# Two-layer block with windowed sink attention, HGRN recurrence and spatial gating

A Trainium2 kernel in Tile, and a series of changes to it. Each change is traced through the code, then its result is given.

For each layer and group of three 128-token tiles, the kernel multiplies split-float32 activations by 256-column weight blocks, which `issue_w` streams through two `wh`/`wl` slots and `next_w` hands out in `wlist` order. After each product has been evacuated from PSUM, `tick` resumes three Python generators once each: `lane_c` (attention), `lane_b` (recurrence) and lane X (`setup_a` or `lane_a`). Their results land in `mix`, which `out_proj` multiplies by `w_out` for the pending group, normalises and writes to `x1` or to the outputs. PE instructions keep program order through `tc.manual_schedule`, Tile orders the data dependences and slots, and `acquire`/`release` add scheduling edges so that a reused ring slot is written after its earlier reader.

## The inputs

The reference program's inputs, by name, type and shape:

~~~text
x_prompt: float32 [1, 1024, 1024]
x_sample: float32 [8, 16, 1024]
cache_k: float32 [2, 8, 128, 2, 64]
cache_v: float32 [2, 8, 128, 2, 64]
state_hgrn: float32 [2, 8, 4, 64, 64]
w_in: float32 [2, 1024, 3072]
ln_v_g: float32 [2, 256]
ln_v_b: float32 [2, 256]
w_s: float32 [2, 4, 128, 128]
b_s: float32 [2, 4, 128]
lb_param: float32 [2, 256]
norm_b_g: float32 [2, 64]
sinks: float32 [2, 8]
w_out: float32 [2, 1024, 1024]
ln_g: float32 [2, 1024]
ln_b: float32 [2, 1024]
~~~

## The kernel

This version passes the check below.

~~~python
import numpy as np
from contextlib import ExitStack
import concourse.bass as bass
import concourse.tile as tile
from concourse import mybir
from concourse._compat import with_exitstack
F32 = mybir.dt.float32
F32R = mybir.dt.float32r
BF16 = mybir.dt.bfloat16
U32 = mybir.dt.uint32
AF = mybir.ActivationFunctionType
ALU = mybir.AluOpType
AX = mybir.AxisListType
PSUM = bass.MemoryType.PSUM
DRAM = bass.MemoryType.DRAM
DEPTH = 2
D = 1024
P = 128
CB = 256
ALPHA = float((2 * DEPTH) ** 0.25)
LN_EPS = 1e-5
RMS_EPS = 1e-6
TINY = float(2.0 ** -60)
NWST = 2
WDVE = (3,)
NB1 = 3
NC4 = 3
EVP = 6000
NMM = 2
BST = 3
NAX = 6
GROUPS = ((0, 1, 2), (3, 4, "s"), (5, 6, 7))
SG = 1
LEVELS = (32, 16, 8, 4)
_O = {}
_off = 0
for _n, _w in (("idn", 128), ("bo", 128), ("mAp", 128), ("mAs", 128), ("m4", 128), ("cos", 144), ("sin", 144),
               ("bo2", 2), ("par", 2), ("mh", 8), ("rmp", 128), ("rms", 128)):
    _O[_n] = (_off, _w)
    _off += _w
NCONST = _off
def _constants():
    c = np.zeros((128, NCONST), np.float32)
    def put(n, a):
        o, w = _O[n]
        c[:, o:o + w] = a
    j = np.arange(128)[:, None]
    i = np.arange(128)[None, :]
    put("idn", np.eye(128))
    put("bo", (j // 64 == i // 64))
    put("mAp", (j // 64 == i // 64) & (i // 8 > j // 8))
    put("mAs", (j // 16 == i // 16) & (i // 8 > j // 8))
    put("m4", (j // 8 == i // 8) & (i // 4 > j // 4))
    inv = np.power(500000.0, -np.arange(0, 16, 2) / 16.0).astype(np.float32)
    pos = np.concatenate([512 + np.tile(np.arange(16), 8), np.arange(1024)]).astype(np.float32)
    ang = (pos[:, None] * inv[None, :]).astype(np.float32).astype(np.float64)
    cos, sin = np.cos(ang), np.sin(ang)
    lay = lambda a: a.reshape(9, 128, 16).transpose(1, 0, 2).reshape(128, 144)
    put("cos", lay(np.concatenate([cos, cos], 1)))
    put("sin", lay(np.concatenate([-sin, sin], 1)))
    put("bo2", (j // 64 == np.arange(2)[None]) / 256.0)
    put("par", (j // 16 % 2 == np.arange(2)[None]))
    put("mh", -0.5)
    t = np.arange(128)
    put("rmp", (t % 64 != 0)[None])
    put("rms", (t % 16 != 0)[None])
    return c
@with_exitstack
def body(ctx: ExitStack, tc: tile.TileContext, A, O, cst):
    nc = tc.nc
    act, dve, pool, pe = nc.scalar, nc.vector, nc.gpsimd, nc.tensor
    kp = ctx.enter_context(tc.tile_pool(name="kp", bufs=1))
    sp = ctx.enter_context(tc.tile_pool(name="sp", bufs=1))
    ps_mm = ctx.enter_context(tc.tile_pool(name="ps_mm", bufs=NMM, space=PSUM))
    ps_ax = ctx.enter_context(tc.tile_pool(name="ps_ax", bufs=NAX, space=PSUM))
    dp = ctx.enter_context(tc.tile_pool(name="dp", bufs=1, space=DRAM))
    uid = [0]
    def T(tag, shape, bufs, dt=F32):
        uid[0] += 1
        return sp.tile(shape, dt, tag=tag, bufs=bufs, name=f"{tag}_{uid[0]}")
    def K(name, shape, dt=F32):
        return kp.tile(shape, dt, tag=name, name=name)
    def MM(shape):
        uid[0] += 1
        return ps_mm.tile(shape, F32, tag="mm", name=f"mm_{uid[0]}")
    def AXT(shape):
        uid[0] += 1
        return ps_ax.tile(shape, F32, tag="ax", name=f"ax_{uid[0]}")
    def copy(o, i):
        return act.activation(o, i, AF.Copy)
    rings = {}
    def acquire(tag, bufs, *writers):
        r = rings.setdefault(tag, [0, []])
        r[0] += 1
        k = r[0] - 1 - bufs
        if k >= 0:
            for w in writers:
                tc.add_manual_dep(w.ins, r[1][k].ins.name, mybir.DependencyInfo(
                    mybir.DependencyClass.NoSync, mybir.DependencyReason.SCHED_ONLY), reason="ring order")
    def release(tag, ins, n=1):
        rings[tag][1] += [ins] * n
    def tt(e, o, a, b, op):
        return e.tensor_tensor(o, a, b, op=op)
    def split(hi, lo, src, lo_eng):
        w = copy(hi, src)
        tt(lo_eng, lo, src, hi.bitcast(F32), ALU.subtract)
        return w
    ct = K("ct", [P, NCONST])
    nc.sync.dma_start(ct[:, 0:P], cst[:, 0:P])
    def C(n):
        o, w = _O[n]
        return ct[:, o:o + w]
    idn, bo, m4 = C("idn"), C("bo"), C("m4").bitcast(U32)
    bo2, par, mh = C("bo2"), C("par"), C("mh")
    cosT = C("cos").rearrange("p (t c) -> p t c", c=16)
    sinT = C("sin").rearrange("p (t c) -> p t c", c=16)
    mrow = K("mrow", [1, 320], BF16)
    dve.memset(mrow[:, 0:64], 1.0)
    dve.memset(mrow[:, 64:128], 0.0)
    dve.memset(mrow[:, 128:192], 1.0)
    dve.memset(mrow[:, 192:320], -1e30)
    m_lo, m_hi, m_neg = mrow[:, 0:128], mrow[:, 64:192], mrow[:, 192:320]
    sinkP = K("sinkP", [P, DEPTH, 8])
    nsinkP = K("nsinkP", [P, DEPTH, 8])
    sinkG = K("sinkG", [64, DEPTH, 2])
    sinkS = K("sinkS", [64, DEPTH, 2, 2])
    nsinkS = K("nsinkS", [64, DEPTH, 2, 2])
    lbt = K("lbt", [P, 2, DEPTH])
    lbm, lbe = K("lbm", [P, 2]), K("lbe", [P, 2, DEPTH])
    lbd, lb, lbo = K("lbd", [P, 2]), K("lb", [P, 2]), K("lbo", [P, 2])
    def params():
        nc.sync.dma_start(ct[:, P:], cst[:, P:])
        nc.sync.dma_start(sinkP.rearrange("p l h -> p (l h)"),
                          A["sinks"].rearrange("l h -> (l h)").partition_broadcast(P))
        dve.tensor_scalar(nsinkP, sinkP, -1.0, None, ALU.mult)
        for r in range(4):
            for l in range(DEPTH):
                nc.sync.dma_start(sinkG[r * 16:(r + 1) * 16, l, :].unsqueeze(2),
                                  A["sinks"][l].rearrange("(g r) -> g r", r=4)[:, r:r + 1].partition_broadcast(16))
        for b in range(2):
            dve.tensor_copy(sinkS[:, :, b, :], sinkG)
        dve.tensor_scalar(nsinkS, sinkS, -1.0, None, ALU.mult)
        for l in range(DEPTH):
            nc.sync.dma_start(lbt[:, :, l], A["lb_param"][l].rearrange("(q p) -> p q", p=P))
        tt(dve, lbm, lbt[:, :, 0], lbt[:, :, 1], ALU.max)
        tt(dve, lbe, lbt, lbm.unsqueeze(2).to_broadcast([P, 2, DEPTH]), ALU.subtract)
        act.activation(lbe, lbe, AF.Exp)
        tt(dve, lbd, lbe[:, :, 0], lbe[:, :, 1], ALU.add)
        dve.reciprocal(lbd, lbd)
        tt(dve, lb, lbe[:, :, 1], lbd, ALU.mult)
        dve.tensor_scalar(lbo, lb, -1.0, 1.0, ALU.mult, ALU.add)
    x1 = dp.tile([9 * P, D], F32, tag="x1", name="x1")
    def xrows(l, t):
        if l > 0:
            i = 0 if t == "s" else t + 1
            return x1[i * P:(i + 1) * P, :]
        return A["x_sample"].rearrange("b t d -> (b t) d") if t == "s" else A["x_prompt"][0, t * P:(t + 1) * P, :]
    def yrows(l, t):
        if l + 1 < DEPTH:
            i = 0 if t == "s" else t + 1
            return x1[i * P:(i + 1) * P, :]
        return O["y_sample"].rearrange("b t d -> (b t) d") if t == "s" else O["y_prompt"][0, t * P:(t + 1) * P, :]
    lay = {l: {} for l in range(DEPTH)}
    def setup_out(l):
        d = lay[l]
        for n, k in (("ln_g", "lng"), ("ln_b", "lnb")):
            d[k] = T(k, [P, D], 1)
            nc.sync.dma_start(d[k], A[n][l].partition_broadcast(P))
    def setup_b(l):
        d = lay[l]
        ng = T("ng", [P, 1], 2)
        for h in range(2):
            nc.sync.dma_start(ng[h * 64:(h + 1) * 64, :], A["norm_b_g"][l].unsqueeze(1))
        dve.tensor_scalar(ng, ng, 0.25, None, ALU.mult)
        S = T("S", [P, 2, 64], 2)
        acquire("S", 1, dve.memset(S, 0.0))
        d["ng"], d["S"] = ng, S
    def setup_a(l):
        d = lay[l]
        for n, k in (("ln_v_g", "vg"), ("ln_v_b", "vb")):
            d[k] = T(k, [P, 256], 1)
            nc.sync.dma_start(d[k], A[n][l].partition_broadcast(P))
        bsP, bsS = T("bsP", [P, 4], 2), T("bsS", [P, 4], 2)
        nc.sync.dma_start(bsP, A["b_s"][l].rearrange("g i -> i g"))
        for b in range(8):
            nc.sync.dma_start(bsS[b * 16:(b + 1) * 16, :], A["b_s"][l][:, 0:16].rearrange("g i -> i g"))
        d["bsP"], d["bsS"] = bsP, bsS
        d["raw"] = []
        raw = T("kvt", [P, 4, P], 1)
        acquire("kvt", 1, nc.sync.dma_start(raw, A["w_s"][l].rearrange("g i j -> i g j")))
        yield
        yield
        wsP, wsS = T("wsP", [P, 4, P], 1), T("wsS", [P, 4, P], 1)
        d["wsP"], d["wsS"] = wsP, wsS
        ps = AXT([P, 4, P])
        for g in range(4):
            tr = pe.transpose(ps[:, g, :], raw[:, g, :], idn)
        release("kvt", tr)
        copy(wsP, ps)
        dve.memset(wsP[64:128, :, 0:64], 0.0)
        raw = T("kvt", [P, 4, P], 1)
        acquire("kvt", 1, pool.memset(raw, 0.0))
        for b in range(8):
            s = slice(b * 16, (b + 1) * 16)
            nc.sync.dma_start(raw[s, :, s], A["w_s"][l][:, 0:16, 0:16].rearrange("g i j -> i g j"))
        for _ in range(3):
            yield
        ps = AXT([P, 4, P])
        for g in range(4):
            tr = pe.transpose(ps[:, g, :], raw[:, g, :], idn)
        release("kvt", tr)
        copy(wsS, ps)
    order = [(l, g) for l in range(DEPTH) for g in range(3)]
    IN_COLS = (2304, 1792, 2048, 1024, 768, 1280, 1536, 256, 2560, 2816, 0, 512)
    wlist = []
    for n, (l, g) in enumerate(order):
        for b, c in enumerate(IN_COLS):
            wlist.append((A["w_in"][l], c))
            if b == 5 and n > 0:
                wlist += [(A["w_out"][order[n - 1][0]], cb * CB) for cb in range(4)]
    wlist += [(A["w_out"][order[-1][0]], cb * CB) for cb in range(4)]
    wq = []
    wpos = [0]
    def issue_w():
        if wpos[0] >= len(wlist):
            return
        src, c0 = wlist[wpos[0]]
        wpos[0] += 1
        with tc.high_priority(offset=4000):
            wh, wl = T("wh", [P, 8, CB], 2, F32R), T("wl", [P, 8, CB], 2, F32R)
            for kk in range(4):
                st = T("wst", [P, 2, CB], NWST)
                nc.sync.dma_start(st, src[kk * 256:(kk + 1) * 256, c0:c0 + CB].rearrange("(k p) n -> p k n", p=P))
                split(wh[:, 2 * kk:2 * kk + 2, :], wl[:, 2 * kk:2 * kk + 2, :], st, dve if kk in WDVE else pool)
        wq.append((wh, wl))
    def next_w():
        w = wq.pop(0)
        issue_w()
        return w
    lanes = {"C": [], "B": [], "X": []}
    def step(name):
        lane = lanes[name]
        if lane:
            try:
                next(lane[0])
            except StopIteration:
                lane.pop(0)
                step(name) if name != "X" else None
    def drain(*names):
        while any(lanes[n] for n in names):
            for n in names:
                step(n)
    def tick():
        for n in ("C", "B", "X"):
            for _ in range(rate.get(n, 1)):
                step(n)
    rate = {}
    def prod(out, lh, ll, rh, rl):
        n = 0
        for a, b in ((lh, rh), (ll, rh), (lh, rl)):
            for k in range(8):
                pe.matmul(out, a(k), b(k), start=n == 0, stop=n == 23)
                n += 1
    def tok_major(w, x, tt_, evac):
        ps = MM([P, CB])
        prod(ps, lambda k: x[0][:, k, tt_ * P:(tt_ + 1) * P], lambda k: x[1][:, k, tt_ * P:(tt_ + 1) * P],
             lambda k: w[0][:, k, :], lambda k: w[1][:, k, :])
        with tc.high_priority(offset=EVP):
            evac(ps)
        tick()
    def feat_major(w, x, u, evac):
        ps = MM([P, 384])
        prod(ps, lambda k: w[0][:, k, u * P:(u + 1) * P], lambda k: w[1][:, k, u * P:(u + 1) * P],
             lambda k: x[0][:, k, :], lambda k: x[1][:, k, :])
        with tc.high_priority(offset=EVP):
            evac(ps)
        tick()
    def silu2(ps, n, out=None):
        t = T("tanh", [P, 384], 1)[:, 0:n]
        act.activation(t, ps, AF.Tanh, scale=0.5)
        out = t if out is None else out
        dve.scalar_tensor_tensor(out, t, 1.0, ps, ALU.add, ALU.mult)
        return out
    def rstd(out, var, eps):
        dve.tensor_scalar(out, var, eps, None, ALU.add)
        pool.tensor_tensor(out, out, mh[:, :out.shape[-1]], op=ALU.pow)
    kT = K("kT", [P, 4, 2, P], F32R)
    xh, xl = K("xh", [P, 8, 384], F32R), K("xl", [P, 8, 384], F32R)
    mixh, mixl = K("mixh", [P, 8, 384], F32R), K("mixl", [P, 8, 384], F32R)
    x, mix = (xh, xl), (mixh, mixl)
    def load_x(l, tiles):
        r = []
        for t in tiles:
            xr = T("xrow", [P, D], 3)
            nc.sync.dma_start(xr, xrows(l, t))
            r.append(xr)
        return r
    def build_x(xr, tl):
        for hf in range(2):
            ps = AXT([P, 4, P])
            for k in range(4):
                pe.transpose(ps[:, k, :], xr[:, (4 * hf + k) * P:(4 * hf + k + 1) * P], idn)
            o = (slice(None), slice(4 * hf, 4 * hf + 4), slice(tl * P, (tl + 1) * P))
            split(xh[o], xl[o], ps, dve)
    def rope(l, t, qk):
        ti = 0 if t == "s" else t + 1
        a, b = T("otmp", [P, 10, 16], 1), T("rot", [P, 10, 16], 1)
        cb = cosT[:, ti:ti + 1, :].to_broadcast([P, 10, 16])
        s0 = sinT[:, ti:ti + 1, 0:8].to_broadcast([P, 10, 8])
        s1 = sinT[:, ti:ti + 1, 8:16].to_broadcast([P, 10, 8])
        tt(dve, a, qk[:, :, 0:16], cb, ALU.mult)
        tt(dve, b[:, :, 0:8], qk[:, :, 8:16], s0, ALU.mult)
        tt(dve, b[:, :, 8:16], qk[:, :, 0:8], s1, ALU.mult)
        tt(dve, qk[:, :, 0:16], a, b, ALU.add)
        if t == "s":
            nc.sync.dma_start(O["new_k_sample"][l].rearrange("b t g d -> (b t) g d"), qk[:, 8:10, :])
        elif t == 7:
            nc.sync.dma_start(O["new_k_prompt"][l, 0], qk[:, 8:10, :])
    def qk_split(qk):
        qhl = T("c4", [P, 8, 2, 64], NC4, F32R)
        acquire("c4", NC4, split(qhl[:, :, 0, :], qhl[:, :, 1, :], qk[:, 0:8, :], dve))
        kd = T("kd", [P, 2, 2, 2, 64], 1, F32R)
        acquire("kd", 1, split(kd[:, :, 0], kd[:, :, 1], qk[:, 8:10, :].unsqueeze(2).to_broadcast([P, 2, 2, 64]), dve))
        return qhl, kd
    def k_transpose(kd):
        ps = AXT([P, 4, P])
        for c in range(4):
            tr = pe.transpose(ps[:, c, :], kd[:, c // 2, c % 2].rearrange("p a d -> p (a d)").bitcast(F32), idn)
        release("kd", tr)
        return ps
    def transposes(qhl, kd, slot, smp):
        copy(kT[:, :, slot, :], k_transpose(kd))
        qT = T("qT", [P, 8, P], 1, F32R)
        for hf in range(2):
            ps = AXT([P, 4, P])
            for h in range(4):
                tr = pe.transpose(ps[:, h, :], qhl[:, 4 * hf + h].rearrange("p a d -> p (a d)").bitcast(F32), idn)
            if smp:
                copy(qT.rearrange("p h t -> p (h t)").rearrange("p (b h i) -> p h b i", h=8, i=16)[:, 4 * hf:4 * hf + 4],
                     ps.rearrange("p h (b i) -> p h b i", i=16))
            else:
                copy(qT[:, 4 * hf:4 * hf + 4, :], ps)
        release("c4", tr)
        return qT
    def scores(l, t, g, qT):
        first, so = t == 0, t % 2
        sl = slice(so * P, (so + 1) * P) if first else slice(0, 256)
        m = T("sm", [P, 20], 12)
        mx, nM, rs, es, rc = (m[:, 4 * i:4 * i + 4] for i in range(5))
        pss = []
        for j in range(2):
            ps = AXT([P, 2, 256])
            pss.append(ps)
            for hh in range(2):
                for c in range(2):
                    kk = kT[:, 2 * g + c, so, :] if first else kT[:, 2 * g + c, :, :].rearrange("p s k -> p (s k)")
                    pe.matmul(ps[:, hh, sl], qT[:, 4 * g + 2 * j + hh, :], kk, start=hh + c == 0, stop=False)
            pe.matmul(ps[:, :, so * P + 64:so * P + 128], m_lo, m_neg, start=False, stop=first)
            if not first:
                pe.matmul(ps[:, :, (1 - so) * P:(1 - so) * P + 64], m_hi, m_neg, start=False, stop=True)
            dve.tensor_reduce(mx[:, 2 * j:2 * j + 2], ps[:, :, sl], AX.X, ALU.max)
        gs = slice(4 * g, 4 * g + 4)
        dve.scalar_tensor_tensor(nM, mx, -0.125, nsinkP[:, l, gs], ALU.mult, ALU.min)
        tt(dve, es, sinkP[:, l, gs], nM, ALU.add)
        pt = T("c4", [P, 4, 256], NC4)
        acquire("c4", NC4, *[act.activation(pt[:, h, sl], pss[h // 2][:, h % 2, sl], AF.Exp, bias=nM[:, h:h + 1],
                                            scale=0.125, accum_out=rs[:, h:h + 1]) for h in range(4)])
        act.activation(es, es, AF.Exp)
        tt(dve, es, es, rs, ALU.add)
        dve.reciprocal(rc, es)
        for h in range(4):
            dve.tensor_scalar(pt[:, h, sl], pt[:, h, sl], rc[:, h:h + 1], None, ALU.mult)
        return pt
    def p_transpose(pt, b, last):
        ps = AXT([P, 4, P])
        for h in range(4):
            tr = pe.transpose(ps[:, h, :], pt[:, h, b * P:(b + 1) * P], idn)
        ph, pl = T("php", [P, 4, P], 4, F32R), T("php", [P, 4, P], 4, F32R)
        acquire("php", 4, split(ph, pl, ps, dve))
        acquire("php", 4)
        if last:
            release("c4", tr)
        return ph, pl
    def attend(g, pso, vv, pp, first, last, oT):
        for n in range(2):
            mm = pe.matmul(pso.rearrange("p h t -> p (h t)"), vv[:, g].rearrange("p a d -> p (a d)"),
                           pp[n].rearrange("p h t -> p (h t)"), start=first and n == 0, stop=last and n == 1)
        release("php", mm, 2)
        if not last:
            return
        po = pso.rearrange("p (r two) t -> p r two t", two=2)
        tmp = T("otmp", [P, 2, P], 1)
        copy(tmp[0:64], po[64:128, :, 0, :])
        copy(tmp[64:128], po[0:64, :, 1, :])
        tt(dve, oT[0:64, 2 * g:2 * g + 2, :], po[0:64, :, 0, :], tmp[0:64], ALU.add)
        tt(dve, oT[64:128, 2 * g:2 * g + 2, :], po[64:128, :, 1, :], tmp[64:128], ALU.add)
    def lane_c(l, tiles, qks, vhl, vprev, vraw, oT):
        todo = [(tl, t) for tl, t in enumerate(tiles) if t != "s"]
        nt = len(todo)
        smp = nt < 3
        blocks = []
        for n, (tl, t) in enumerate(todo):
            for g in range(2):
                bs = [(1 - t % 2, vhl[tl - 1] if tl else vprev)] if t else []
                blocks.append((n, tl, t, g, bs + [(t % 2, vhl[tl])]))
        pre = qk_split(qks[todo[0][0]])
        yield
        qT = transposes(*pre, todo[0][1] % 2, False)
        yield
        pts, pps, pso = {}, {}, {}
        sgen = None
        for k in range(2 * len(blocks) + 4):
            u, ph = divmod(k, 2)
            if u >= 2 and u - 2 < len(blocks):
                n, tl, t, g, bs = blocks[u - 2]
                if ph == 0:
                    pso[u - 2] = AXT([P, 4, P])
                if ph < len(bs):
                    attend(g, pso[u - 2], bs[ph][1], pps.pop((u - 2, ph)), ph == 0, ph == len(bs) - 1,
                           oT[:, :, tl * P:(tl + 1) * P])
            if u >= 1 and u - 1 < len(blocks):
                bs = blocks[u - 1][4]
                if ph < len(bs):
                    pps[(u - 1, ph)] = p_transpose(pts[u - 1], bs[ph][0], ph == len(bs) - 1)
            if ph == 0 and u < len(blocks):
                n, tl, t, g, bs = blocks[u]
                pts[u] = scores(l, t, g, qT)
                if g == 0:
                    pre = qk_split(qks[todo[n + 1][0]]) if n + 1 < nt else (qk_split(qks[2]) if smp else None)
            if ph == 1 and u < len(blocks) and blocks[u][3] == 1:
                n = blocks[u][0]
                if n + 1 < nt:
                    qT = transposes(*pre, todo[n + 1][1] % 2, False)
                elif smp:
                    sgen = attn_sample(l, pre, oT[:, :, 2 * P:3 * P], vraw)
                    next(sgen)
            elif sgen is not None:
                next(sgen)
            yield
        if sgen is not None:
            yield from sgen
    def attn_sample(l, pre, oT, vown):
        qT = transposes(*pre, 1, True).rearrange("p h t -> p (h t)")
        ld = {}
        def load_k(bp):
            ckr = T("ckr", [P, 2, 2, 64], 1)
            nc.sync.dma_start(ckr.rearrange("p b g d -> p b (g d)"),
                              A["cache_k"][l, 2 * bp:2 * bp + 2].rearrange("b r g d -> r b (g d)"))
            return ckr
        def load_v(bp):
            cvr = T("cvr", [P, 4, 64], 1)
            nc.sync.dma_start(cvr.rearrange("p (b g) d -> p b (g d)", b=2),
                              A["cache_v"][l, 2 * bp:2 * bp + 2].rearrange("b r g d -> r b (g d)"))
            vnr = T("vnr", [16, 4, 64], 1)
            for b in range(2):
                r0 = (2 * bp + b) * 16
                nc.sync.dma_start(vnr[:, 2 * b:2 * b + 2, :].rearrange("p g d -> p (g d)"), vown[r0:r0 + 16, :])
            return cvr, vnr
        def k_split(ckr, b):
            kdc = T("kd", [P, 2, 2, 2, 64], 1, F32R)
            acquire("kd", 1, split(kdc[:, :, 0], kdc[:, :, 1], ckr[:, b].unsqueeze(2).to_broadcast([P, 2, 2, 64]), dve))
            return kdc
        ckr = load_k(0)
        yield
        psn = AXT([64, 8, 2, 16])
        for b in range(8):
            for g in range(2):
                for c in range(2):
                    pe.matmul(psn[:, b, g, :], qT[:, b * 128 + g * 64:b * 128 + g * 64 + 64],
                              kT[:, 2 * g + c, 1, b * 16:(b + 1) * 16], start=c == 0, stop=c == 1)
        sn = T("sn", [64, 16, 16], 1)
        copy(sn, psn.rearrange("p b g k -> p (b g) k"))
        mxn = T("mxn", [64, 16], 1)
        dve.tensor_reduce(mxn, sn, AX.X, ALU.max)
        kd = k_split(ckr, 0)
        yield
        kTc, pts, pcs, vs = {}, {}, {}, {}
        NB = 4
        for k in range(2 * NB + 6):
            u, ph = divmod(k, 2)
            if ph == 0 and 0 <= u - 3 < NB:
                bp = u - 3
                vc, vn, pc, pw = pcs.pop(bp)
                pso = AXT([P, 4, 64])
                for n in range(4):
                    vv = vc[:, n].rearrange("p a d -> p (a d)")
                    vw = vn[:, n].rearrange("p a d -> p (a d)")
                    for q, (a, b) in enumerate(((vv, pc[:, 0, n]), (vv, pc[:, 1, n]), (vw, pw[:, 0, n]),
                                                (vw, pw[:, 1, n]))):
                        mm = pe.matmul(pso[:, n, :], a, b, start=q == 0, stop=q == 3)
                release("php", mm, 4)
                po = pso.rearrange("p (b g) (r two t) -> p b (g r) two t", b=2, two=2, t=16)
                tmp = T("otmp", [P, 2, 4, 16], 1)
                for b in range(2):
                    bs = slice((2 * bp + b) * 16, (2 * bp + b + 1) * 16)
                    copy(tmp[0:64, b], po[64:128, b, :, 0, :])
                    copy(tmp[64:128, b], po[0:64, b, :, 1, :])
                    tt(dve, oT[0:64, :, bs], po[0:64, b, :, 0, :], tmp[0:64, b], ALU.add)
                    tt(dve, oT[64:128, :, bs], po[64:128, b, :, 1, :], tmp[64:128, b], ALU.add)
            if ph == 0 and 0 <= u - 2 < NB:
                bp = u - 2
                pt = pts.pop(bp)
                psc = AXT([P, 4, 64])
                for n in range(4):
                    pe.transpose(psc[:, n, :], pt[:, n, 0:128], idn[0:64, 0:64])
                psw = AXT([16, 4, 64])
                for n in range(4):
                    tr = pe.transpose(psw[:, n, :], pt[:, n, 128:144], idn[0:64, 0:64])
                release("c4", tr)
                cvr, vnr = vs.pop(bp)
                vc = T("php", [P, 4, 2, 64], 4, F32R)
                acquire("php", 4, split(vc[:, :, 0, :], vc[:, :, 1, :], cvr, dve))
                vn = T("php", [16, 4, 2, 64], 4, F32R)
                acquire("php", 4, split(vn[:, :, 0, :], vn[:, :, 1, :], vnr, dve))
                pc = T("php", [P, 2, 4, 64], 4, F32R)
                acquire("php", 4, split(pc[:, 0], pc[:, 1], psc, dve))
                pw = T("php", [16, 2, 4, 64], 4, F32R)
                acquire("php", 4, split(pw[:, 0], pw[:, 1], psw, dve))
                pcs[bp] = (vc, vn, pc, pw)
            if ph == 0 and 0 <= u - 1 < NB:
                bp = u - 1
                ps = AXT([64, 4, P])
                for b in range(2):
                    for g in range(2):
                        q0 = (2 * bp + b) * 128 + g * 64
                        for c in range(2):
                            mm = pe.matmul(ps[:, 2 * b + g, :], qT[:, q0:q0 + 64], kTc[bp][:, b, 2 * g + c, :],
                                           start=c == 0, stop=c == 1)
                release("c4", mm)
                m = T("sm", [64, 24], 12)
                mx, nM, rs, es, dn, rc = (m[:, 4 * i:4 * i + 4] for i in range(6))
                sk = sinkS[:, l].rearrange("p b g -> p (b g)")
                dve.tensor_reduce(mx, ps, AX.X, ALU.max)
                tt(dve, mx, mx, mxn[:, 4 * bp:4 * bp + 4], ALU.max)
                dve.scalar_tensor_tensor(nM, mx, -0.125, nsinkS[:, l].rearrange("p b g -> p (b g)"), ALU.mult, ALU.min)
                tt(dve, es, sk, nM, ALU.add)
                act.activation(es, es, AF.Exp)
                pt = T("c4", [64, 4, 144], NC4)
                nb = nM.unsqueeze(2)
                w0 = dve.scalar_tensor_tensor(pt[:, :, 0:128], ps, 0.125, nb.to_broadcast([64, 4, 128]), ALU.mult,
                                              ALU.add)
                w1 = dve.scalar_tensor_tensor(pt[:, :, 128:144], sn[:, 4 * bp:4 * bp + 4, :], 0.125,
                                              nb.to_broadcast([64, 4, 16]), ALU.mult, ALU.add)
                acquire("c4", NC4, w0, w1)
                act.activation(pt, pt, AF.Exp)
                dve.tensor_reduce(rs, pt, AX.X, ALU.add)
                tt(dve, dn, rs, es, ALU.add)
                dve.reciprocal(rc, dn)
                tt(dve, pt, pt, rc.unsqueeze(2).to_broadcast([64, 4, 144]), ALU.mult)
                pts[bp] = pt
                vs[bp] = load_v(bp)
            if u < NB:
                if ph == 0:
                    kTc[u] = T("c4", [P, 2, 4, P], NC4, F32R)
                wr = copy(kTc[u][:, ph], k_transpose(kd))
                if ph == 0:
                    acquire("c4", NC4, wr)
                    kd = k_split(ckr, 1)
                    if u + 1 < NB:
                        ckr = load_k(u + 1)
                elif u + 1 < NB:
                    kd = k_split(ckr, 0)
            yield
    def blk(a, s):
        return a.rearrange("p c (n s) -> p c n s", s=s)
    def dv(a, dl, base=0):
        o = {1: 256, 2: 448, 3: 576}[dl] - base
        return a[:, o:o + 64 * (4 - dl)].rearrange("p (c n s) -> p c n s", c=2, s=4 - dl)
    def hpre(t, tl, q2, kk, G):
        sl = slice(tl * P, (tl + 1) * P)
        smp = t == "s"
        levels = LEVELS[2:] if smp else LEVELS
        nl = len(levels)
        CH = 16 if smp else 64
        Gt, qt, kt = G[:, :, sl], q2[:, :, sl], kk[:, :, sl]
        X, F = T("X", [P, 4, 2, P], 1), T("F", [P, 640], 1)
        QG, D0 = (T(k, [P, 2, P], 1) for k in ("EG", "D0"))
        KD = F[:, 0:256].rearrange("p (c t) -> p c t", c=2)
        gl = blk(Gt, CH)[:, :, :, CH - 1:CH]
        tt(dve, F[:, 0:256].rearrange("p (c n s) -> p c n s", c=2, s=CH), gl.to_broadcast([P, 2, P // CH, CH]),
           blk(Gt, CH), ALU.subtract)
        g4, q4, k4 = blk(Gt, 4), blk(qt, 4), blk(kt, 4)
        for dl in (1, 2, 3):
            tt(dve, dv(F, dl), g4[:, :, :, dl:], g4[:, :, :, 0:4 - dl], ALU.subtract)
        act.activation(F, F, AF.Exp)
        act.activation(QG, Gt, AF.Exp)
        EG = T("egl", [P, 2, P // CH], 2)
        dve.tensor_copy(EG, blk(QG, CH)[:, :, :, CH - 1])
        xw = []
        for li, s in enumerate(levels):
            gv, xv = blk(Gt, 2 * s), blk(X[:, li], 2 * s)
            M = gv[:, :, :, s - 1:s].to_broadcast([P, 2, P // (2 * s), s])
            xw.append(tt(dve, xv[:, :, :, 0:s], M, gv[:, :, :, 0:s], ALU.subtract))
            xw.append(tt(dve, xv[:, :, :, s:], gv[:, :, :, s:], M, ALU.subtract))
        acquire("X", 1, *xw)
        act.activation(X[:, 0:nl], X[:, 0:nl], AF.Exp)
        tt(pool, KD, kt, KD, ALU.mult)
        for li, s in enumerate(levels):
            xv = blk(X[:, li], 2 * s)
            tt(pool, xv[:, :, :, 0:s], xv[:, :, :, 0:s], blk(kt, 2 * s)[:, :, :, 0:s], ALU.mult)
            tt(dve, xv[:, :, :, s:], xv[:, :, :, s:], blk(qt, 2 * s)[:, :, :, s:], ALU.mult)
        tt(pool, D0, qt, kt, ALU.mult)
        for dl in (1, 2, 3):
            tt(pool, dv(F, dl), dv(F, dl), k4[:, :, :, 0:4 - dl], ALU.mult)
            tt(dve, dv(F, dl), dv(F, dl), q4[:, :, :, dl:], ALU.mult)
        tt(pool, QG, qt, QG, ALU.mult)
        return X, F, D0, EG, QG, KD
    def lane_b(l, tiles, q2, kk, G, zb, vts):
        d = lay[l]
        hs = [(h, slice((h % 2) * 64, (h % 2) * 64 + 64), h // 2) for h in range(4)]
        pre = hpre(tiles[0], 0, q2, kk, G)
        fin = None
        yield
        for tl, t in enumerate(tiles):
            X, F, D0, EG, QG, KD = pre
            smp = t == "s"
            vt = vts[tl]
            sl = slice(tl * P, (tl + 1) * P)
            pst = AXT([P, 4, P])
            for c in range(2):
                pe.transpose(pst[:, c, :], KD[:, c, :], idn)
                pe.transpose(pst[:, 2 + c, :], vt[:, c * P:(c + 1) * P], idn)
            kvt = T("kvt", [P, 4, P], 1)
            acquire("kvt", 1, copy(kvt, pst))
            KDt, vT = kvt[:, 0:2, :].rearrange("p c t -> p (c t)"), kvt[:, 2:4, :]
            i8 = 0 if smp else 2
            psA = [AXT([P, 2, 2, P]) for _ in range(2)]
            def xx(h, li, s):
                return X[(h % 2) * 64:(h % 2) * 64 + 64, li, h // 2, s]
            for c in range(2):
                for lv in range(2):
                    for u in range(2):
                        f = xx(2 * c + u, i8 + lv, slice(0, P))
                        mm = pe.matmul(psA[u][:, c, lv, :], f, f, start=True, stop=True)
            if not smp:
                for h in range(4):
                    for a in range(4):
                        j, i = slice(32 * a, 32 * a + 16), slice(32 * a + 16, 32 * a + 32)
                        pe.matmul(psA[h % 2][j, h // 2, 0, i], xx(h, 1, j), xx(h, 1, i), start=True, stop=True)
                    for a in range(2):
                        j, i = slice(64 * a, 64 * a + 32), slice(64 * a + 32, 64 * a + 64)
                        mm = pe.matmul(psA[h % 2][j, h // 2, 0, i], xx(h, 0, j), xx(h, 0, i), start=True, stop=True)
            release("X", mm)
            AT = T("AT", [P, 4, P], 1)
            mA = C("mAs" if smp else "mAp")
            for u in range(2):
                au = AT.rearrange("p (c u) t -> p u c t", u=2)[:, u]
                tt(dve, au, psA[u][:, :, 0, :], mA.unsqueeze(1).to_broadcast([P, 2, P]), ALU.mult)
                dve.copy_predicated(au, m4.unsqueeze(1).to_broadcast([P, 2, P]), psA[u][:, :, 1, :])
            if fin is not None:
                fin()
            yield
            psd, pse = AXT([P, 2, P]), AXT([P, 384])
            pe.matmul(psd, bo, D0, start=True, stop=True)
            pe.matmul(pse, bo, F[:, 256:640], start=True, stop=True)
            dirc = T("t1b", [P, 2, P], NB1)
            v4, dd4 = blk(vT, 4), blk(dirc, 4)
            tt(dve, dirc, psd, vT, ALU.mult)
            for dl in (1, 2, 3):
                tt(dve, dv(F, dl), dv(pse, dl, 256), v4[:, :, :, 0:4 - dl], ALU.mult)
            for dl in (1, 2, 3):
                tt(pool, dd4[:, :, :, dl:4], dd4[:, :, :, dl:4], dv(F, dl), ALU.add)
            if smp:
                st = T("X", [P, 8, 2, 64], 1)
                sld = []
                for b in range(8):
                    ld = nc.sync.dma_start(st[:, b], A["state_hgrn"][l, b].rearrange("(c u) k v -> (u k) c v", u=2))
                    sld.append(ld)
                acquire("X", 1, *sld)
            yield
            pso = AXT([P, 2, P])
            for h, hp, c in hs:
                pe.matmul(pso[hp, c, :], vt[:, h * 64:(h + 1) * 64], AT[:, h, :], start=c == 0, stop=False)
            if smp:
                for b in range(8):
                    bs = slice(b * 16, (b + 1) * 16)
                    for h, hp, c in hs:
                        pe.matmul(pso[hp, c, bs], st[hp, b, c, :], QG[hp, c, bs], start=False, stop=b == 7 and c == 1)
                vm = F[:, 0:512].rearrange("p (u c) -> p u c", u=2)
                for u in range(2):
                    dve.tensor_scalar(vm[:, u, :], vt, par[:, u:u + 1], None, ALU.mult)
            else:
                psks = []
                for ch in range(2):
                    psk = AXT([P, 2, 64])
                    psks.append(psk)
                    rows = slice(64 * ch, 64 * ch + 64)
                    for h, hp, c in hs:
                        mk = pe.matmul(psk[hp, c, :], KDt[rows, h * 64:(h + 1) * 64], vt[rows, h * 64:(h + 1) * 64],
                                  start=True, stop=True)
                release("kvt", mk)
                def inter(ch):
                    cs = slice(64 * ch, 64 * ch + 64)
                    S = d["S"]
                    for h, hp, c in hs:
                        pe.matmul(pso[hp, c, cs], S[hp, c, :], QG[hp, c, cs], start=False, stop=ch == 1 and c == 1)
                    Sn = T("S", [P, 2, 64], 2)
                    for c in range(2):
                        up = dve.scalar_tensor_tensor(Sn[:, c, :], S[:, c, :], EG[:, c, ch:ch + 1],
                                                      psks[ch][:, c, :], ALU.mult, ALU.add)
                    if t == 7 and ch == 1:
                        release("S", up)
                    d["S"] = Sn
                inter(0)
            yield
            if smp:
                for q in range(4):
                    psk = AXT([P, 2, 2, 64])
                    for b2 in range(2):
                        b = 2 * q + b2
                        rows = slice(32 * q, 32 * q + 32)
                        for h, hp, c in hs:
                            mk = pe.matmul(psk[hp, b2, c, :], KDt[rows, h * 64:(h + 1) * 64],
                                           vm[rows, b2, h * 64:(h + 1) * 64], start=True, stop=True)
                    for b2 in range(2):
                        b = 2 * q + b2
                        for c in range(2):
                            up = dve.scalar_tensor_tensor(st[:, b, c, :], st[:, b, c, :], EG[:, c, b:b + 1],
                                                          psk[:, b2, c, :], ALU.mult, ALU.add)
                release("X", up)
                release("kvt", mk)
                for b in range(8):
                    nc.sync.dma_start(O["new_hgrn_sample"][l, b].rearrange("(c u) k v -> (u k) c v", u=2), st[:, b])
            else:
                inter(1)
                if t == 7:
                    nc.sync.dma_start(O["new_hgrn_prompt"][l, 0].rearrange("(c u) k v -> (u k) c v", u=2), d["S"])
            o = T("t1b", [P, 2, P], NB1)
            tt(dve, o, pso, dirc, ALU.add)
            sq = T("t1b", [P, 2, P], NB1)
            tt(dve, sq, o, o, ALU.mult)
            if tl < 2:
                pre = hpre(tiles[tl + 1], tl + 1, q2, kk, G)
            yield
            psm = AXT([P, 4])
            for c in range(2):
                pe.matmul(psm[:, 2 * c:2 * c + 2], sq[:, c, :], bo2, start=True, stop=True)
            r4 = T("sm", [P, 4], 12)
            rstd(r4, psm, RMS_EPS)
            rx = T("t1b", [P, 4, 64], NB1)
            dve.tensor_copy(rx, r4.unsqueeze(2).to_broadcast([P, 4, 64]))
            yield
            def fin(o=o, rx=rx, sl=sl):
                psr = AXT([P, 2, P])
                for c in range(2):
                    pe.transpose(psr[:, c, :], rx[:, 2 * c:2 * c + 2, :].rearrange("p h v -> p (h v)"), idn)
                tt(dve, o, psr, o, ALU.mult)
                dve.scalar_tensor_tensor(o, o, d["ng"][:, 0:1], zb[:, :, sl], ALU.mult, ALU.mult)
                split(mix[0][:, 2:4, sl], mix[1][:, 2:4, sl], o, pool)
        yield
        fin()
    def lane_a(l, g, v3, u3):
        d = lay[l]
        runs = [(0, 2, "P"), (2, 3, "S")] if g == SG else [(0, 3, "P")]
        for q in range(2):
            ps = AXT([P, 2, 3, 64])
            for a, b, m in runs:
                for e in range(2):
                    gg = 2 * q + e
                    pe.matmul(ps[:, e, a:b, :], d["ws" + m][:, gg, :], v3[:, a:b, gg * 64:(gg + 1) * 64],
                              start=True, stop=True)
            for a, b, m in runs:
                for e in range(2):
                    gg = 2 * q + e
                    cs = slice(gg * 64, (gg + 1) * 64)
                    dve.scalar_tensor_tensor(u3[:, a:b, cs], ps[:, e, a:b, :], d["bs" + m][:, gg:gg + 1], u3[:, a:b, cs],
                                             ALU.add, ALU.mult)
        yield
        yield
        for c in range(2):
            ps = AXT([P, 384])
            for tl in range(3):
                pe.transpose(ps[:, tl * P:(tl + 1) * P], u3[:, tl, c * P:(c + 1) * P], idn)
            split(mix[0][:, c, :], mix[1][:, c, :], ps, dve)
    def out_proj(l, tiles, bl=None):
        d = lay[l]
        if "lng" not in d:
            setup_out(l)
        ys = load_x(l, tiles)
        sts = [T("lst", [P, 4, 6], 3) for _ in tiles]
        for cb in range(4):
            w = next_w()
            if cb == BST and bl is not None:
                lanes["B"].append(bl)
            for tl, t in enumerate(tiles):
                cs = slice(cb * CB, (cb + 1) * CB)
                def ev(ps):
                    dve.scalar_tensor_tensor(ys[tl][:, cs], ys[tl][:, cs], ALPHA, ps, ALU.mult, ALU.add)
                    dve.bn_stats(sts[tl][:, cb, :], ys[tl][:, cs])
                    if cb == 3:
                        out_norm(l, t, ys[tl], sts[tl])
                tok_major(w, mix, tl, ev)
    def out_norm(l, t, y, st):
        d = lay[l]
        mv = T("sm", [P, 4], 12)
        dve.bn_aggr(mv[:, 0:2], st.rearrange("p a b -> p (a b)"))
        rstd(mv[:, 2:3], mv[:, 1:2], LN_EPS)
        dve.scalar_tensor_tensor(y, y, mv[:, 0:1], d["lng"], ALU.subtract, ALU.mult)
        dve.scalar_tensor_tensor(y, y, mv[:, 2:3], d["lnb"], ALU.mult, ALU.add)
        nc.sync.dma_start(yrows(l, t), y)
    ctx.enter_context(tc.manual_schedule(engines={mybir.EngineType.PE}))
    xrs = load_x(0, GROUPS[0])
    issue_w()
    params()
    pending = None
    vprev = None
    for tl in range(3):
        build_x(xrs[tl], tl)
    for n, (l, g) in enumerate(order):
        tiles = GROUPS[g]
        if g == 0:
            setup_b(l)
        d = lay[l]
        qks = [T("qk", [P, 10, 64], 3) for _ in tiles]
        vhl = [T("vhl", [P, 2, 2, 64], 4, F32R) if t != "s" else None for t in tiles]
        vraw = T("vraw", [P, 128], 1) if g > 0 else None
        w = next_w()
        for tl, t in enumerate(tiles):
            def ev(ps):
                dve.tensor_copy(qks[tl][:, 8:10, :], ps[:, 0:128].rearrange("p (g d) -> p g d", g=2))
                v = ps[:, 128:256].rearrange("p (g d) -> p g d", g=2)
                if t != "s":
                    split(vhl[tl][:, :, 0, :], vhl[tl][:, :, 1, :], v, dve)
                if t in ("s", 7):
                    copy(vraw, ps[:, 128:256])
                    dst = O["new_v_sample"][l].rearrange("b t g d -> (b t) (g d)") if t == "s" else \
                        O["new_v_prompt"][l, 0].rearrange("r g d -> r (g d)")
                    nc.sync.dma_start(dst, vraw)
            tok_major(w, x, tl, ev)
        for qb in range(2):
            w = next_w()
            for tl, t in enumerate(tiles):
                def ev(ps):
                    copy(qks[tl][:, 4 * qb:4 * qb + 4, :], ps.rearrange("p (h d) -> p h d", h=4))
                    if qb == 1:
                        rope(l, t, qks[tl])
                tok_major(w, x, tl, ev)
        drain("B", "X")
        oT = T("oT", [P, 4, 384], 1)
        lanes["C"].append(lane_c(l, tiles, qks, vhl, vprev, vraw, oT))
        vprev = vhl[2] if g != SG else vhl[1]
        if g == 0:
            lanes["X"].append(setup_a(l))
        fr, q2, kk, G, zb = (T("t3k", [P, 2, 384], 5) for _ in range(5))
        w = next_w()
        for u in range(2):
            feat_major(w, x, u, lambda ps: copy(fr[:, u, :], ps))
        act.activation(fr, fr, AF.Sigmoid)
        if l > 0:
            for u in range(2):
                dve.tensor_scalar(fr[:, u, :], fr[:, u, :], lbo[:, u:u + 1], lb[:, u:u + 1], ALU.mult, ALU.add)
        dve.tensor_scalar(kk, fr, -1.0, 1.0, ALU.mult, ALU.add)
        dve.tensor_scalar(fr, fr, 1.0, TINY, ALU.min, ALU.max)
        act.activation(fr, fr, AF.Ln)
        for u in range(2):
            for tl, t in enumerate(tiles):
                ts = slice(tl * P, (tl + 1) * P)
                dve.tensor_tensor_scan(G[:, u, ts], C("rms" if t == "s" else "rmp"), fr[:, u, ts], 0.0, ALU.mult, ALU.add)
        w = next_w()
        for u in range(2):
            feat_major(w, x, u, lambda ps: silu2(ps, 384, q2[:, u, :]))
        vts = [T("vt", [P, 256], 3) for _ in range(3)]
        w = next_w()
        for tl in range(3):
            tok_major(w, x, tl, lambda ps: copy(vts[tl], ps))
        bl = lane_b(l, tiles, q2, kk, G, zb, vts)
        if pending is not None:
            out_proj(*pending, bl)
        else:
            lanes["B"].append(bl)
        w = next_w()
        for u in range(2):
            feat_major(w, x, u, lambda ps: silu2(ps, 384, zb[:, u, :]))
        v3 = T("t3k", [P, 3, 256], 5)
        w = next_w()
        mv = T("sm", [P, 3, 2], 12)
        for tl in range(3):
            def ev(ps):
                copy(v3[:, tl, :], ps)
                st = T("sm", [P, 6], 12)
                dve.bn_stats(st, v3[:, tl, :])
                dve.bn_aggr(mv[:, tl, :], st)
            tok_major(w, x, tl, ev)
        rs = T("sm", [P, 3], 12)
        rstd(rs, mv[:, :, 1], LN_EPS)
        for tl in range(3):
            dve.tensor_scalar(v3[:, tl, :], v3[:, tl, :], mv[:, tl, 0:1], rs[:, tl:tl + 1], ALU.subtract, ALU.mult)
        tt(pool, v3, v3, d["vg"].unsqueeze(1).to_broadcast([P, 3, 256]), ALU.mult)
        tt(pool, v3, v3, d["vb"].unsqueeze(1).to_broadcast([P, 3, 256]), ALU.add)
        if g == SG:
            nc.sync.dma_start(O["new_sgu_v_sample"][l].rearrange("b t c -> (b t) c"), v3[:, 2, :])
        while lanes["C"]:
            step("C")
            step("B")
        for cb in range(2):
            w = next_w()
            for u in range(2):
                c = 2 * cb + u
                def ev(ps):
                    z = silu2(ps, 384)
                    y = oT[:, c, :]
                    dve.scalar_tensor_tensor(y, y, 0.5, z, ALU.mult, ALU.mult)
                    split(mix[0][:, 4 + c, :], mix[1][:, 4 + c, :], y, pool)
                feat_major(w, x, u, ev)
        nxt = order[n + 1] if n + 1 < len(order) else None
        if nxt:
            xrs = load_x(nxt[0], GROUPS[nxt[1]])
        u3 = T("oT", [P, 3, 256], 1)
        w = next_w()
        for tl in range(3):
            tok_major(w, x, tl, lambda ps: copy(u3[:, tl, :], ps))
        drain("X")
        w = next_w()
        for tl in range(3):
            def ev(ps):
                z = silu2(ps, 256)
                dve.scalar_tensor_tensor(u3[:, tl, :], u3[:, tl, :], 0.5, z, ALU.mult, ALU.mult)
            tok_major(w, x, tl, ev)
            if nxt:
                build_x(xrs[tl], tl)
        lanes["X"].append(lane_a(l, g, v3, u3))
        pending = (l, tiles)
    drain("B", "X")
    out_proj(*pending)
_INS = ["x_prompt", "x_sample", "cache_k", "cache_v", "state_hgrn", "w_in", "ln_v_g", "ln_v_b", "w_s", "b_s",
        "lb_param", "norm_b_g", "sinks", "w_out", "ln_g", "ln_b"]
_OUTS = [("y_prompt", (1, 1024, 1024)), ("y_sample", (8, 16, 1024)), ("new_k_prompt", (2, 1, 128, 2, 64)),
         ("new_v_prompt", (2, 1, 128, 2, 64)), ("new_hgrn_prompt", (2, 1, 4, 64, 64)),
         ("new_k_sample", (2, 8, 16, 2, 64)), ("new_v_sample", (2, 8, 16, 2, 64)),
         ("new_hgrn_sample", (2, 8, 4, 64, 64)), ("new_sgu_v_sample", (2, 8, 16, 256))]
def kernel(**inputs):
    import concourse.bacc as bacc
    from concourse.bass_utils import run_bass_kernel_spmd
    nc = bacc.Bacc("TRN2", target_bir_lowering=False, num_devices=1)
    arrays, A, O = {}, {}, {}
    for n in _INS:
        a = np.ascontiguousarray(inputs[n])
        arrays[f"in_{n}"] = a
        A[n] = nc.dram_tensor(f"in_{n}", a.shape, mybir.dt.from_np(a.dtype), kind="ExternalInput").ap()
    arrays["in_const"] = _constants()
    cst = nc.dram_tensor("in_const", (128, NCONST), F32, kind="ExternalInput").ap()
    for n, s in _OUTS:
        O[n] = nc.dram_tensor(f"out_{n}", s, F32, kind="ExternalOutput").ap()
    with tile.TileContext(nc, schedule_with_timeline_sim=True) as tc:
        body(tc, A, O, cst)
    r = run_bass_kernel_spmd(nc, [arrays], core_ids=[0])
    return tuple(r.results[0][f"out_{n}"] for n, _ in _OUTS)
~~~

## The check

Each version is built for the chip and then run in the instruction-level simulator with its race detector on. The run must end, and the outputs must be finite and agree with the reference within bounds. A version can fail by a data race (a PSUM bank conflict among them), a semaphore race, a deadlock, NaN or inf, wrong values, a read of memory that it has not written, or a refusal by the build. The simulator fills memory that was never written with NaN and refuses most reads of bytes that still belong to an earlier tile. Tile gives a tile its slot at its first write; tiles of one tag take their slots in the order in which the code first writes them, while other ready work may be reordered; a deadlock over slots is found when the kernel is built.

## Change 1, to the kernel above

~~~diff
--- before.py
+++ after.py
@@ -22,13 +22,13 @@
 RMS_EPS = 1e-6
 TINY = float(2.0 ** -60)
 NWST = 2
-WDVE = (3,)
+WDVE = ()
 NB1 = 3
 NC4 = 3
-EVP = 6000
+EVP = 0
 NMM = 2
-BST = 3
 NAX = 6
+WP = 4000
 GROUPS = ((0, 1, 2), (3, 4, "s"), (5, 6, 7))
 SG = 1
 LEVELS = (32, 16, 8, 4)
@@ -216,7 +216,7 @@
     for n, (l, g) in enumerate(order):
         for b, c in enumerate(IN_COLS):
             wlist.append((A["w_in"][l], c))
-            if b == 5 and n > 0:
+            if b == 2 and n > 0:
                 wlist += [(A["w_out"][order[n - 1][0]], cb * CB) for cb in range(4)]
     wlist += [(A["w_out"][order[-1][0]], cb * CB) for cb in range(4)]
     wq = []
@@ -772,7 +772,7 @@
             for tl in range(3):
                 pe.transpose(ps[:, tl * P:(tl + 1) * P], u3[:, tl, c * P:(c + 1) * P], idn)
             split(mix[0][:, c, :], mix[1][:, c, :], ps, dve)
-    def out_proj(l, tiles, bl=None):
+    def out_proj(l, tiles):
         d = lay[l]
         if "lng" not in d:
             setup_out(l)
@@ -780,8 +780,6 @@
         sts = [T("lst", [P, 4, 6], 3) for _ in tiles]
         for cb in range(4):
             w = next_w()
-            if cb == BST and bl is not None:
-                lanes["B"].append(bl)
             for tl, t in enumerate(tiles):
                 cs = slice(cb * CB, (cb + 1) * CB)
                 def ev(ps):
@@ -839,6 +837,8 @@
         oT = T("oT", [P, 4, 384], 1)
         lanes["C"].append(lane_c(l, tiles, qks, vhl, vprev, vraw, oT))
         vprev = vhl[2] if g != SG else vhl[1]
+        if pending is not None:
+            out_proj(*pending)
         if g == 0:
             lanes["X"].append(setup_a(l))
         fr, q2, kk, G, zb = (T("t3k", [P, 2, 384], 5) for _ in range(5))
@@ -863,11 +863,7 @@
         w = next_w()
         for tl in range(3):
             tok_major(w, x, tl, lambda ps: copy(vts[tl], ps))
-        bl = lane_b(l, tiles, q2, kk, G, zb, vts)
-        if pending is not None:
-            out_proj(*pending, bl)
-        else:
-            lanes["B"].append(bl)
+        lanes["B"].append(lane_b(l, tiles, q2, kk, G, zb, vts))
         w = next_w()
         for u in range(2):
             feat_major(w, x, u, lambda ps: silu2(ps, 384, zb[:, u, :]))
@@ -889,9 +885,7 @@
         tt(pool, v3, v3, d["vb"].unsqueeze(1).to_broadcast([P, 3, 256]), ALU.add)
         if g == SG:
             nc.sync.dma_start(O["new_sgu_v_sample"][l].rearrange("b t c -> (b t) c"), v3[:, 2, :])
-        while lanes["C"]:
-            step("C")
-            step("B")
+        drain("C")
         for cb in range(2):
             w = next_w()
             for u in range(2):
~~~

The change calls `out_proj` right after `lane_c` is queued, moves the `w_out` blocks in `wlist` to match, sets `EVP` to 0, empties `WDVE`, and replaces the joint C and B stepping with `drain("C")`. Two things are to be checked: whether `lane_b` emits the `S` release before `setup_b` acquires `S` for the next layer, and whether `wlist` order equals the order of `next_w` calls.

`acquire` computes `k = r[0] - 1 - bufs`, so the second `S` acquire, in `setup_b(1)`, indexes the first release. That release sits in `inter(1)` for `t == 7`, the third tile of group (0, 2). `lane_b` yields once after `hpre` and five times per tile, and `inter(1)` runs in a tile's fourth part, so resumption 1 + 10 + 4 = 15 reaches it. The lane is queued after the `vts` block. The ticks that follow number 2 (`zb`), 3 (`v3`), 4 (gates), 3 (`u3`) and 3 (last block), which is 15; `drain("C")` steps only C. The entry exists when `setup_b(1)` runs.

From n = 1 on, a group calls `next_w` three times, four times in `out_proj`, then nine times. `wlist` holds `IN_COLS` entries 0 to 2, four `w_out` blocks, then entries 3 to 11. With the closing `out_proj`, calls and entries are both 96.

`drain("B", "X")` finishes the pending group's lanes before `out_proj` reads `mix`, and the next `lane_b` is queued after that call, so `mix` holds one group's data throughout the call. `EVP` is only a priority offset and `WDVE` only names the engine of a split; Tile still orders their data.

Verdict: it passes the check.

Result: the version passed the check.

## Change 2, on top of change 1

~~~diff
--- before.py
+++ after.py
@@ -22,13 +22,9 @@
 RMS_EPS = 1e-6
 TINY = float(2.0 ** -60)
 NWST = 2
-WDVE = ()
+WDVE = (3,)
 NB1 = 3
 NC4 = 3
-EVP = 0
-NMM = 2
-NAX = 6
-WP = 4000
 GROUPS = ((0, 1, 2), (3, 4, "s"), (5, 6, 7))
 SG = 1
 LEVELS = (32, 16, 8, 4)
@@ -71,8 +67,8 @@
     act, dve, pool, pe = nc.scalar, nc.vector, nc.gpsimd, nc.tensor
     kp = ctx.enter_context(tc.tile_pool(name="kp", bufs=1))
     sp = ctx.enter_context(tc.tile_pool(name="sp", bufs=1))
-    ps_mm = ctx.enter_context(tc.tile_pool(name="ps_mm", bufs=NMM, space=PSUM))
-    ps_ax = ctx.enter_context(tc.tile_pool(name="ps_ax", bufs=NAX, space=PSUM))
+    ps_mm = ctx.enter_context(tc.tile_pool(name="ps_mm", bufs=2, space=PSUM))
+    ps_ax = ctx.enter_context(tc.tile_pool(name="ps_ax", bufs=6, space=PSUM))
     dp = ctx.enter_context(tc.tile_pool(name="dp", bufs=1, space=DRAM))
     uid = [0]
     def T(tag, shape, bufs, dt=F32):
@@ -189,7 +185,6 @@
         raw = T("kvt", [P, 4, P], 1)
         acquire("kvt", 1, nc.sync.dma_start(raw, A["w_s"][l].rearrange("g i j -> i g j")))
         yield
-        yield
         wsP, wsS = T("wsP", [P, 4, P], 1), T("wsS", [P, 4, P], 1)
         d["wsP"], d["wsS"] = wsP, wsS
         ps = AXT([P, 4, P])
@@ -203,8 +198,7 @@
         for b in range(8):
             s = slice(b * 16, (b + 1) * 16)
             nc.sync.dma_start(raw[s, :, s], A["w_s"][l][:, 0:16, 0:16].rearrange("g i j -> i g j"))
-        for _ in range(3):
-            yield
+        yield
         ps = AXT([P, 4, P])
         for g in range(4):
             tr = pe.transpose(ps[:, g, :], raw[:, g, :], idn)
@@ -265,15 +259,13 @@
         ps = MM([P, CB])
         prod(ps, lambda k: x[0][:, k, tt_ * P:(tt_ + 1) * P], lambda k: x[1][:, k, tt_ * P:(tt_ + 1) * P],
              lambda k: w[0][:, k, :], lambda k: w[1][:, k, :])
-        with tc.high_priority(offset=EVP):
-            evac(ps)
+        evac(ps)
         tick()
     def feat_major(w, x, u, evac):
         ps = MM([P, 384])
         prod(ps, lambda k: w[0][:, k, u * P:(u + 1) * P], lambda k: w[1][:, k, u * P:(u + 1) * P],
              lambda k: x[0][:, k, :], lambda k: x[1][:, k, :])
-        with tc.high_priority(offset=EVP):
-            evac(ps)
+        evac(ps)
         tick()
     def silu2(ps, n, out=None):
         t = T("tanh", [P, 384], 1)[:, 0:n]
~~~

The change shortens the yields in `setup_a`, drops the `tc.high_priority` wrapper around `evac(ps)`, writes the PSUM pool sizes as literals, and gives the fourth weight split to `dve`. Two things are to be checked: whether every `kvt` acquire in `setup_a` and `lane_b` follows the release it depends on, and whether the `mm`, `wst`, `wh` and `wl` slots are freed without a circular wait.

`setup_a` now has two yields, so three resumptions run it: the ticks of `fr` u = 0, `fr` u = 1 and `q2` u = 0. They emit acquire, then release and second acquire, then second release. `lane_b` is queued after `vts`, and its second resumption, in the tick of `zb` u = 1, makes the third acquire, which indexes the second release. Each later tile acquires in its first part and releases in its third or, for `"s"`, fourth. Layer 1's first acquire is the twelfth; it indexes the eleventh release, emitted before `drain("B", "X")` returns.

The removed wrapper carried offset `EVP` = 0. The pools stay at 2 + 6 tiles of at most 2 KiB, which fills the eight banks. `next_w` pops block j and loads block j+1 into the slots of block j-1, whose products and evacuations are already emitted. An `mm` tile waits for the evacuation two products back, and a `wst` tile for the split two chunks back. The fourth split on `dve` waits on that same earlier work, so every wait points backwards and no circle closes.

Verdict: it passes the check.

Result: the version passed the check.

## Change 3, to the kernel above

~~~diff
--- before.py
+++ after.py
@@ -27,7 +27,7 @@
 NC4 = 3
 EVP = 6000
 NMM = 2
-BST = 3
+BST = 2
 NAX = 6
 GROUPS = ((0, 1, 2), (3, 4, "s"), (5, 6, 7))
 SG = 1
~~~

The change sets `BST` to 2, so `out_proj` queues `lane_b` one weight block earlier and `lane_b` takes three more steps before `out_proj` ends. Two things are to be checked: whether `out_proj` has issued all its reads of `mix` before `fin` writes `mix[0][:, 2:4, sl]`, and whether both halves of `zb` are written before the first `fin` reads `zb[:, :, sl]`.

`out_proj` makes twelve `tok_major` calls on `mix`, three per block. With the lane queued at `cb == 2`, the ticks of blocks 2 and 3 give `lane_b` resumptions 1 to 6. The first resumption ends after `hpre` and the next five cover tile 0, so the first `fin` runs in resumption 7, after all twelve products are emitted. The `mix` order holds.

Resumption 7 comes in the next tick, which belongs to `feat_major` for `zb` with u = 0. In group (0, 1) the events are: `silu2` writes `zb[:, 0, :]`, and with that first write `zb` takes a slot; `tick` steps B; tile 1's first part calls `fin`, which reads `zb[:, :, sl]` with both halves. `zb[:, 1, :]` is written only by the following `feat_major`, u = 1.

A group first-writes six `t3k` tiles into 5 slots, so this slot is a reused one, and the 1536 bytes per partition of the second half still belong to an earlier `t3k` tile. The simulator refuses that read; a chip would gate heads 2 and 3 with stale data.

Verdict: it reads memory that it has not written, or goes out of bounds.

Result: the version read memory that it had not written, or went out of bounds.

~~~text
RuntimeError: Attempt to read data for sbuf tensor t3k_383_2589 (id: 281) accessed memory that's potentially conflicting with
  - t3k_166_1186 (line 80, id: 141)
~~~

## Change 4, to the kernel above

~~~diff
--- before.py
+++ after.py
@@ -189,7 +189,6 @@
         raw = T("kvt", [P, 4, P], 1)
         acquire("kvt", 1, nc.sync.dma_start(raw, A["w_s"][l].rearrange("g i j -> i g j")))
         yield
-        yield
         wsP, wsS = T("wsP", [P, 4, P], 1), T("wsS", [P, 4, P], 1)
         d["wsP"], d["wsS"] = wsP, wsS
         ps = AXT([P, 4, P])
@@ -203,8 +202,7 @@
         for b in range(8):
             s = slice(b * 16, (b + 1) * 16)
             nc.sync.dma_start(raw[s, :, s], A["w_s"][l][:, 0:16, 0:16].rearrange("g i j -> i g j"))
-        for _ in range(3):
-            yield
+        yield
         ps = AXT([P, 4, P])
         for g in range(4):
             tr = pe.transpose(ps[:, g, :], raw[:, g, :], idn)
~~~

The change removes one yield before the first group of transposes in `setup_a` and two before the second, so the lane finishes in three steps. Two things are to be checked: whether the in-order PE transposes of `raw` form no circular wait with the `kvt` loads and the `wst` and `wh` slots, and whether each `kvt` acquire, `lane_b`'s included, follows the earlier release.

PE runs in program order. `setup_a` is resumed in the ticks of `fr` u = 0, `fr` u = 1 and `q2` u = 0, so the first transposes follow both `fr` products and the second follow the first `q2` product. The first wait for one load, whose `kvt` slot is empty in layer 0 and was last read by tile 7's `psk` products in layer 1. The second wait for the memset and eight loads, which need only the first transposes. The block issued by the `q2` call of `next_w` takes the `wh` and `wl` slots of the `fr` block, whose readers precede both sets, and its `wst` slots are freed by the splits of the block before and by its own. The following block is issued after the second set. No `kvt` load needs a weight slot, so no circle closes.

The `kvt` calls run acquire, release, acquire, release, ending in the third tick. `lane_b` is queued after `vts`, at least four ticks further on, and in layer 0 its first acquire indexes the second release. Each tile releases before the next tile acquires, and `drain("B", "X")` completes layer 0's eleven releases before the twelfth acquire, layer 1's first.

Verdict: it passes the check.

Result: the version passed the check.

## Change 5, to the kernel above

~~~diff
--- before.py
+++ after.py
@@ -216,7 +216,7 @@
     for n, (l, g) in enumerate(order):
         for b, c in enumerate(IN_COLS):
             wlist.append((A["w_in"][l], c))
-            if b == 5 and n > 0:
+            if b == 2 and n > 0:
                 wlist += [(A["w_out"][order[n - 1][0]], cb * CB) for cb in range(4)]
     wlist += [(A["w_out"][order[-1][0]], cb * CB) for cb in range(4)]
     wq = []
~~~

The change places the four `w_out` blocks of the previous group after the third `IN_COLS` entry in `wlist` instead of after the sixth. Two things are to be checked: whether each `next_w()` call in the group loop and in `out_proj` receives the block its consumer expects, and whether `wq` holds an entry at every `next_w()` call through the last `out_proj`.

The group loop calls `next_w` for kv, two q blocks, `fr`, `q2` and `vts`; then `out_proj(*pending, bl)` calls it four times; then `zb` and the rest follow. For n > 0 the list now reads `IN_COLS` entries 0 to 2, four `w_out` blocks, entries 3 to 11. `next_w` pops in list order without looking at the consumer. So from group (0, 1) on, `fr`, `q2` and `vts` multiply `x` by `w_out` columns 0, 256 and 512. `out_proj` receives `w_out` column 768 for its block 0, then `w_in` columns 1024, 768 and 1280 for blocks 1 to 3. From `zb` onwards the two orders agree again.

The counts do match: 72 input blocks and 24 output blocks make 96 entries for 96 calls, and `wq` starts with one block that each call but the last replaces. Every block is `[P, 8, CB]`, so nothing is refused. All six groups get a wrong result: the first through its `out_proj`, called in group (0, 1), and the others through their gates and values. `x1` carries the errors into layer 1 and every output.

Verdict: it gives wrong values.

Result: the version gave wrong values.

~~~text
output 0 (1, 1024, 1024): relative error 1.413e+00 (under 2e-2 is asked for); farthest at (0, 534, 446): -3.9619715213775635 for 3.7215099334716797
output 1 (8, 16, 1024): relative error 1.409e+00 (under 2e-2 is asked for); farthest at (0, 10, 305): -3.848405361175537 for 3.108370304107666
output 2 (2, 1, 128, 2, 64): relative error 9.740e-01 (under 2e-2 is asked for); farthest at (1, 0, 54, 1, 43): 3.4819765090942383 for -2.0094473361968994
output 3 (2, 1, 128, 2, 64): relative error 9.815e-01 (under 2e-2 is asked for); farthest at (1, 0, 35, 0, 50): -3.1747074127197266 for 2.524481773376465
output 4 (2, 1, 4, 64, 64): relative error 1.110e+00 (under 2e-2 is asked for); farthest at (0, 0, 3, 57, 1): -0.7431798577308655 for 1.8800230026245117
[cut]
~~~

## Change 6, on top of change 1

~~~diff
--- before.py
+++ after.py
@@ -189,7 +189,6 @@
         raw = T("kvt", [P, 4, P], 1)
         acquire("kvt", 1, nc.sync.dma_start(raw, A["w_s"][l].rearrange("g i j -> i g j")))
         yield
-        yield
         wsP, wsS = T("wsP", [P, 4, P], 1), T("wsS", [P, 4, P], 1)
         d["wsP"], d["wsS"] = wsP, wsS
         ps = AXT([P, 4, P])
@@ -226,7 +225,7 @@
             return
         src, c0 = wlist[wpos[0]]
         wpos[0] += 1
-        with tc.high_priority(offset=4000):
+        with tc.high_priority(offset=WP):
             wh, wl = T("wh", [P, 8, CB], 2, F32R), T("wl", [P, 8, CB], 2, F32R)
             for kk in range(4):
                 st = T("wst", [P, 2, CB], NWST)
~~~

The change removes one yield ahead of the first transposes in `setup_a` and passes `WP` instead of the literal 4000 to `tc.high_priority` in `issue_w`. Two things are to be checked: whether both `kvt` tiles of `setup_a` are released before `lane_b` acquires `kvt`, and whether `WP` is defined and gives the weight loads an offset under which no slot wait becomes circular.

`setup_a` now has one yield before the first transposes and three before the second, so five resumptions finish it. Resumption 2 emits the first release and the second acquire, and resumption 5 the second release. Lane X is queued before the `fr` block, and the ticks of `fr` (2), `q2` (2) and `vts` (3) number seven, so the fifth falls in the first `vts` tick. `lane_b` is queued after the seventh. Its first resumption runs only `hpre`; the second, in the tick of `zb` u = 1, acquires `kvt` in layer 0 with `k = 3 - 1 - 1 = 1`, the second release, which exists. Layer 1 runs the same steps after `drain("B", "X")` has emitted layer 0's eleven releases.

`WP = 4000` is a module constant of the version it starts from, so `offset=WP` passes the same number as the literal. A block issued by `next_w` reuses the `wh` and `wl` slots of the block before the one popped, whose products are already emitted. On `pool`, the memset of `raw` waits for the first transposes, which wait for a `kvt` load; the splits of the block issued for `vts` wait for `fr` products ahead of those transposes. Every wait points to earlier work.

Verdict: it passes the check.

Result: the version passed the check.

## Change 7, on top of change 1

~~~diff
--- before.py
+++ after.py
@@ -22,13 +22,13 @@
 RMS_EPS = 1e-6
 TINY = float(2.0 ** -60)
 NWST = 2
-WDVE = ()
+WDVE = (3,)
 NB1 = 3
 NC4 = 3
 EVP = 0
 NMM = 2
+BST = 3
 NAX = 6
-WP = 4000
 GROUPS = ((0, 1, 2), (3, 4, "s"), (5, 6, 7))
 SG = 1
 LEVELS = (32, 16, 8, 4)
@@ -216,7 +216,7 @@
     for n, (l, g) in enumerate(order):
         for b, c in enumerate(IN_COLS):
             wlist.append((A["w_in"][l], c))
-            if b == 2 and n > 0:
+            if b == 5 and n > 0:
                 wlist += [(A["w_out"][order[n - 1][0]], cb * CB) for cb in range(4)]
     wlist += [(A["w_out"][order[-1][0]], cb * CB) for cb in range(4)]
     wq = []
@@ -772,7 +772,7 @@
             for tl in range(3):
                 pe.transpose(ps[:, tl * P:(tl + 1) * P], u3[:, tl, c * P:(c + 1) * P], idn)
             split(mix[0][:, c, :], mix[1][:, c, :], ps, dve)
-    def out_proj(l, tiles):
+    def out_proj(l, tiles, bl=None):
         d = lay[l]
         if "lng" not in d:
             setup_out(l)
@@ -780,6 +780,8 @@
         sts = [T("lst", [P, 4, 6], 3) for _ in tiles]
         for cb in range(4):
             w = next_w()
+            if cb == BST and bl is not None:
+                lanes["B"].append(bl)
             for tl, t in enumerate(tiles):
                 cs = slice(cb * CB, (cb + 1) * CB)
                 def ev(ps):
@@ -837,8 +839,6 @@
         oT = T("oT", [P, 4, 384], 1)
         lanes["C"].append(lane_c(l, tiles, qks, vhl, vprev, vraw, oT))
         vprev = vhl[2] if g != SG else vhl[1]
-        if pending is not None:
-            out_proj(*pending)
         if g == 0:
             lanes["X"].append(setup_a(l))
         fr, q2, kk, G, zb = (T("t3k", [P, 2, 384], 5) for _ in range(5))
~~~

The change restores `WDVE = (3,)`, `BST`, the `bl` parameter of `out_proj` and the later `w_out` position in `wlist`, and deletes the `out_proj(*pending)` call that follows the queuing of `lane_c`. Two things are to be checked: whether each group's `pending` reaches an `out_proj` call that writes its `yrows`, and whether `next_w` calls consume `wlist` in the order it lists the blocks.

Each group ends with `pending = (l, tiles)`, which overwrites the previous value. The one remaining call, `out_proj(*pending)`, stands after the loop and receives (1, (5, 6, 7)). `x1` is written by `nc.sync.dma_start(yrows(l, t), y)` in `out_norm`, reached from `out_proj`, and `yrows` names `x1` only for l = 0. So all nine row tiles of `x1` stay unwritten. At n = 2, `nxt` is (1, 0), and `load_x` takes `xrows(1, 0)`, which is `x1[P:2 * P, :]`: 128 × 1024 floats that nothing has filled. The simulator holds NaN there, and the load brings a whole tile of NaN towards `build_x`.

`wlist` still places four `w_out` blocks after `IN_COLS` entry 5, but no call inside the loop belongs to them. In group (0, 1), `zb`, `v3` and the two gate blocks take `w_out` data, and the later calls stay shifted. That second fault starts earlier, yet it yields finite numbers that only the final comparison would judge. The load of `x1` meets NaN while the kernel is still running, so it is seen first.

Verdict: it produces NaN or inf.

Result: the version produced NaN or inf.

~~~text
NonfiniteError: x1_87 has 131072 nan elements, 100%
~~~
